# A change to a kernel

A Trainium2 kernel in raw Bass. Each change is traced through the code before it is run; then its result is given, and at the end why.

## The inputs

From the reference program:

~~~python
D_MODEL = 1024
BATCH = 1
SEQ = 128
DEPTH = 2
DEC_BATCH = 1
DEC_SEQ = 512
PAST_LEN = 128
GRID_W = 64
EPS = 1e-6
N_MOD = 6
SSD_HEADDIM = 64
SSD_HEADS = D_MODEL // SSD_HEADDIM
SSD_INNER = SSD_HEADS * SSD_HEADDIM
SSD_GROUPS = 2
SSD_STATE = 128
SSD_CONV_W = 3
SSD_CHUNK = 128
SSD_XBC = SSD_INNER + 2 * SSD_GROUPS * SSD_STATE
SC_WIDTH = D_MODEL
SC_CONV_W = 3
MIX0_IN = SSD_INNER + SSD_XBC + 2 * SSD_HEADS + 3 * SC_WIDTH
MIX0_OUT = SSD_INNER + SC_WIDTH
NA_HEAD_DIM = 64
NA_HEADS = D_MODEL // NA_HEAD_DIM
NA_INNER = NA_HEADS * NA_HEAD_DIM
NA_KH = 8
NA_KW = 16
Q_BLOCK = 128
D_FF = ((8 * D_MODEL // 3 + 255) // 256) * 256
FFN_CONV_W = 3
N_SSD_LAYERS = (DEPTH + 1) // 2
N_NA_LAYERS = DEPTH // 2
kernel_name = 'hybrid_ssd_conv_natten_prefix_dit_step'
~~~

The reference program's inputs, by name, type and shape:

~~~text
x_prompt: float32 [1, 128, 1024]
x_sample: float32 [1, 512, 1024]
state_ssd: float32 [1, 1, 2, 16, 64, 128]
cache_k: float32 [1, 1, 128, 16, 64]
cache_v: float32 [1, 1, 128, 16, 64]
c: float32 [1, 1024]
c_ctx: float32 [1024]
ada_w: float32 [2, 1024, 6144]
ada_b: float32 [2, 6144]
norm_mix_g: float32 [2, 1024]
norm_ffn_g: float32 [2, 1024]
ssd_w_in: float32 [1, 1024, 5664]
ssd_conv_w: float32 [1, 3, 1536]
ssd_conv_b: float32 [1, 1536]
ssd_dt_bias: float32 [1, 2, 16]
ssd_a_log: float32 [1, 2, 16]
ssd_d: float32 [1, 2, 16]
ssd_norm_g: float32 [1, 1024]
sc_conv_w: float32 [1, 3, 1024]
mix0_w_out: float32 [1, 2048, 1024]
na_w_qkv: float32 [1, 1024, 3072]
na_rpb: float32 [1, 16, 15, 31]
na_w_out: float32 [1, 1024, 1024]
ffn_w_gate: float32 [2, 1024, 2816]
ffn_w_up: float32 [2, 1024, 2816]
ffn_conv_w: float32 [2, 3, 2816]
ffn_w_down: float32 [2, 2816, 1024]
final_norm_g: float32 [1024]
~~~

## The kernel

This version passes the check below. Parts that the changes do not touch are left out, as marked.

~~~python
from contextlib import ExitStack, contextmanager
import concourse.bass as bass
from concourse import mybir
F32 = mybir.dt.float32
F32R = mybir.dt.float32r
I32 = mybir.dt.int32
ALU = mybir.AluOpType
ACT = mybir.ActivationFunctionType
P = 128
D = 1024
C = D // P
NCTX, NLAT = 128, 512
PAD = 4
LAT0 = NCTX + PAD
T = LAT0 + NLAT
HALF = T // 2
NB0 = HALF - LAT0
HEADS, HD, NS = 16, 64, 128
GROUPS = 2
LC = NLAT // P
NC = LC + 1
EPS = 1e-6
GRID_W = 64
ROWS = NLAT // GRID_W
QW, SPAN = 16, 32
# ... lines 26 to 30 left out
FF = 2816
FC = FF // P
FA = 12
FB = FC - FA
KINDS = 5
K_DA, K_SUM, K_DT, K_END, K_DEC = range(KINDS)
RAW, RING = 2, 4
MODS = 6
DEPTH = 2
OUT_ACT, OUT_DVE = (0, 2), (1, 3, 4)
OWN = 3
# ... lines 42 to 47 left out
MIX_SLOTS = 4 * C
OUT_SLOTS = 2 * C
QKV_SLOTS = 3 * C
NA_SLOTS = C
SLOT_IN = 0
SLOT_MIX = SLOT_IN + IN_SLOTS
SLOT_OUT = SLOT_MIX + MIX_SLOTS
FFN_SLOTS = 2 * FC + 2 * 2 * C
SLOT_FFN = [SLOT_OUT + OUT_SLOTS, SLOT_OUT + OUT_SLOTS + FFN_SLOTS + QKV_SLOTS + NA_SLOTS]
SLOT_QKV = SLOT_FFN[0] + FFN_SLOTS
SLOT_NA = SLOT_QKV + QKV_SLOTS
ALL_SLOTS = SLOT_FFN[1] + FFN_SLOTS
TILE_MIX = IN_SLOTS
TILE_OUT = TILE_MIX + MIX_SLOTS
FFN_TILES = 2 * FC + 2 * C
TILE_FFN = [TILE_OUT + C, TILE_OUT + C + FFN_TILES + QKV_SLOTS + C]
TILE_QKV = TILE_FFN[0] + FFN_TILES
TILE_NA = TILE_QKV + QKV_SLOTS
# ... lines 66 to 68 left out
R_C, R_CCTX, R_NMIX, R_NFFN, R_FIN, R_SNORM, R_CW, R_CB = 0, 8, 16, 32, 48, 56, 64, 100
R_ADAB, R_SCW = P, P + 96
R_FW = [2 * P, 3 * P]
XBC = 12
WIN = [32, 24, 8, 0]
# ... lines 74 to 78 left out
    def did(self, ins):
        ins.then_inc(self.sem, 1)
        self.n += 1
    def wait(self):
        self.eng.wait_ge(self.sem, self.base + self.n)
    def then_wait(self, ins):
        self.did(ins)
        self.wait()
    @contextmanager
    def loop(self, count, per):
        start = self.base + self.n
        with self.eng.Fori(0, count) as i:
            self.base, self.n = start + i * per, 0
            yield i
            assert self.n == per, f"steps per iteration: {self.n}"
        self.base, self.n = start + count * per, 0
def trunk(nc, x_prompt, x_sample, state_ssd, cache_k, cache_v, c, c_ctx, ada_w, ada_b, norm_mix_g, norm_ffn_g,
# ... lines 96 to 100 left out
    with ExitStack() as ctx:
# ... lines 102 to 110 left out
        act_hi = sb("act_hi", [P, C * T], F32R)
        outs_at = -(-nc.sbuf_base // 32) * 32
        act_lo = sb("act_lo", [P, C * T], F32R)
        assert nc.sbuf_base == outs_at + C * T * 4, (nc.sbuf_base, outs_at)
        ident = sb("ident", [P, P])
        ones = sb("ones", [P, P])
        eps = sb("eps", [P, 2])
# ... lines 118 to 123 stand in the diff
        csil_w = sb("csil_w", [P, C, ADA_COLS])
# ... lines 125 to 129 left out
        mod = sb("mod", [P, DEPTH * MODS, C, 2])
        scale_a = sb("scale_a", [P, C, 2])
# ... lines 132 to 135 left out
        def at(name, off, shape, dt=F32):
            n = 4
            for s in shape[1:]:
                n *= s
            assert off + n <= arena_bytes, (name, off + n, arena_bytes)
            return nc.alloc_sbuf_tensor_at(name, shape, dt, offset=at_base + off)
# ... lines 142 to 144 left out
        AFTER = X0 + CT
        ROW = 2592
# ... lines 147 to 155 left out
        rinv = at("rinv", AFTER + ROW, [P, T])
# ... lines 157 to 159 left out
        acc = at("acc", N0, [P, T])
# ... lines 161 to 166 stand in the diff
        first += [nc.alloc_sbuf_tensor_at(f"first{5 + n}", [P, C, 2 * P], F32, offset=first_lo_at + n * 2 * C * P * 4) for n in range(2)]
        xs = at("xs", 0, [P, C * T])
        xs_lo = at("xs_lo", 0, [P, C * T], F32R)
# ... lines 170 to 204 left out
        fg = [at("fg0", FA * T * 4, [P, T + 2]), at("fg1", FA * T * 4 + ROW, [P, T + 2])]
        ft = [at("ft0", FA * T * 4 + 2 * ROW, [P, T]), at("ft1", FA * T * 4 + 3 * ROW, [P, T])]
        fe = [at("fe0", FA * T * 4 + 4 * ROW, [P, T]), at("fe1", FA * T * 4 + 5 * ROW, [P, T])]
        fa = [at("fa0", FA * T * 4 + 6 * ROW, [P, T]), at("fa1", AFTER + FA * T * 4, [P, T])]
        TQ = NLAT + NCTX
        kt = at("kt", 0, [P, C * TQ])
        qt = at("qt", C * TQ * 4, [P, C * TQ])
        vwin = at("vwin", 2 * C * TQ * 4, [P, 8 * P])
# ... lines 213 to 222 left out
        bias = na("bias", [P, 2, 3, 384])
        vs = na("vs", [P, TQ])
# ... lines 225 to 238 left out
        ps = ctx.enter_context(nc.psum_tensor("ps", [P, 8, 512], F32))
        S = {n: sem(n) for n in (
# ... lines 241 to 245 left out
            "squares_ready squares_used squares_summed roots_ready token_inverse rinv_spread scaled_ready rinv_ready pool_scaled act_high "
            "act_ready x_spilled x_reloaded wdt_loaded wdt_ready dt_summed sc_ready sums_ready group_summed "
# ... lines 248 to 254 stand in the diff
        V = lambda s: ps[:, 2 * s:2 * s + 2, 0:HALF]
# ... lines 256 to 262 stand in the diff
        def rows(dram, k0, k1, col):
            return dram.rearrange("(k p) n -> p k n", p=P)[:, k0:k1, bass.ds(col, P)]
# ... lines 265 to 268 left out
        def _(sp):
# ... lines 270 to 380 left out
            for s in range(2):
                sp.wait_ge(S[f"tile_free{s}"], TILE_QKV // 2)
# ... lines 383 to 386 left out
            def window_load(hh, windows):
# ... lines 388 to 393 stand in the diff
            sp.dma_start(vc[:], cache_v[0, 0].rearrange("s h d -> s (h d)")).then_inc(S["caches_loaded"], 16)
# ... lines 395 to 419 left out
        def _(pool):
# ... lines 421 to 439 left out
            def norm(n):
                pool.wait_ge(S["rinv_ready"], n + 1)
                for q in range(C - OWN):
                    g.tensor_tensor(nx[:, q], x[:, (OWN + q) * T:(OWN + q + 1) * T], rinv[:], ALU.mult).then_inc(S["pool_scaled"], 1)
# ... lines 444 to 447 left out
                low(SLOT_IN, 0, s)
# ... lines 449 to 459 stand in the diff
            pool.wait_ge(S["x_spilled"], 32)
# ... lines 461 to 463 left out
            with pool.Fori(0, C) as i:
                for hh in range(2):
                    pool.wait_ge(S[f"win_loaded{hh}"], 128 * i + 128)
                    pool.wait_ge(S["bias_used"], 2 * i + hh + 1)
                    for t in range(3):
                        dst = bias[:, hh, t, 0:256].rearrange("p (k r c) -> p k r c", k=2, r=ROWS)
                        w = win[:, hh, :, TSTART[t]:TSTART[t] + SPAN].rearrange("p r (k c) -> p k r c", k=2)
                        m = masks[:, t, :].rearrange("p (k c) -> p k c", k=2).unsqueeze(2).broadcast_to([P, 2, ROWS, QW])
                        last = g.tensor_tensor(dst, w, m, ALU.add)
                    last.then_inc(S["bias_ready"], 1)
# ... lines 474 to 480 stand in the diff
        def chunk_of(buf, k, cols=slice(0, T)):
            return buf[:, k * T + cols.start:k * T + cols.stop]
# ... lines 483 to 489 stand in the diff
                    hi, lo = w_hi[:, s, k * P:k * P + P], w_lo[:, s, k * P:k * P + P]
                    start, stop = first and k == ks[0], last and k == ks[-1]
                    for h in range(2):
                        cols = slice(h * HALF, h * HALF + HALF)
                        out = ps[:, 2 * tset + h, 0:HALF]
                        t.matmul(out, hi, chunk_of(src_hi, k0 + k, cols), start=start, stop=False)
                        t.matmul(out, hi, chunk_of(src_lo, k0 + k, cols), start=False, stop=False)
# ... lines 497 to 502 stand in the diff
            def tile_free(tb, per, i, k):
# ... lines 504 to 514 stand in the diff
                    pe.wait_ge(S["mod_ready"], 1 + C)
                pe.wait_ge(S["squares_used"], C * (n + 1))
                token_sums(bank, P).then_inc(S["squares_summed"], 1)
# ... lines 518 to 522 left out
            def norm_spread(n):
                bank = 2 if n == 0 else 6
                pe.wait_ge(S["token_inverse"], n + 1)
                t.matmul(ps[:, bank + 1, 0:P], rinv_t[:, LC, 0:1].broadcast_to([P, P]), ident[:], start=True, stop=True
                         ).then_inc(S["rinv_spread"], 1)
# ... lines 528 to 535 stand in the diff
                    for b in range(2):
# ... lines 537 to 719 left out
            with pe.Fori(0, 2) as i:
                for q in range(ADA_STEPS):
                    pair, n = q // 2, q % 2
                    slot = SLOT_OUT + 4 * pair
                    if n == 0:
                        for k in range(2):
                            pe.wait_ge(S["low_split"], slot + k + 1 + 8 * i)
                            tile_free(TILE_OUT + 2 * pair, 4, i, k)
# ... lines 728 to 745 stand in the diff
                        for q in range(2):
# ... lines 747 to 751 left out
                            half_slot(k, (2 * m + q) % RING, range(nf // 2), f_hi, f_lo, q == 0, q == 1, k0=q * (nf // 2),
                                      before=("ffn_ready", ready - nf + q * (nf // 2) + 1) if k == 0 else None
                                      ).then_inc(S["slot_used"], 1)
# ... lines 755 to 765 left out
                    b, tb = b + 2 * C, tb + C
            def turn_out(i, k):
                m = 2 * i + k
                pe.wait_ge(S["gx_ready"], m + 1)
                pe.wait_ge(S["out_copied"], m + 1)
# ... lines 771 to 781 stand in the diff
                bank = 4 + 2 * (s % 2)
# ... lines 783 to 794 stand in the diff
                mm = t.transpose(ps[:, 4 + n // 4, (n % 4) * P:(n % 4) * P + P], kc[:, n * P:n * P + P], ident[:])
# ... lines 796 to 800 left out
            for s in range(2):
                pe.wait_ge(S[f"tile_free{s}"], TILE_NA // 2)
# ... lines 803 to 866 left out
# ... lines 867 to 875 stand in the diff
            token_sums(0, 0).then_inc(S["token_sums"], 1)
        @block.scalar
        def _(act):
            a = nc.scalar.activation
            st = Steps(act, S["act"])
            def split(b, i, s):
                act.wait_ge(S[f"raw_loaded{s % RAW}"], slot16(b, i, s))
                if not (isinstance(i, int) and b + s + 4 * i < RING):
                    act.wait_ge(S["slot_used"], b + s - RING + 1 + 4 * i)
# ... lines 885 to 893 stand in the diff
                a(eps[:, 1:2], eps[:, 0:1], ACT.Sqrt)
                act.wait_ge(S["squares_summed"], n + 1)
                a(root_t.rearrange("p n q -> p (n q)"), ps[:, bank, P:P + 2 * NC], ACT.Sqrt, scale=1.0 / D, bias=eps[:, 0:1]
# ... lines 897 to 906 stand in the diff
                scaled(n, c)
                for lo, hi, stream in STREAMS:
                    ins = a(act_hi[:, bass.ds(c * T + lo, hi - lo)], nt[:, s, lo:hi], ACT.Identity,
                            bias=mod[:].rearrange("p m c s -> p (m c s)")[:, bass.ds((shift * C + c) * 2 + stream, 1)])
                ins.then_inc(S["act_high"], 1)
            def normed_all(n, shift):
                with act.Fori(0, OWN // 2) as i:
                    for s in range(2):
                        normed(n, 2 * i + s, s, shift)
                normed(n, OWN - 1, (OWN - 1) % 2, shift)
                for q in range(C - OWN):
                    c0 = OWN + q
                    act.wait_ge(S["pool_scaled"], (C - OWN) * (n - (n > 0)) + q + 1)
                    for lo, hi, stream in STREAMS:
                        ins = a(nx[:, q, lo:hi], nx[:, q, lo:hi], ACT.Identity, scale=scale_a[:, c0, stream:stream + 1],
# ... lines 922 to 931 stand in the diff
                a(arow[:], ps[:, bank, :], ACT.Copy).then_inc(S["row_copied"], 1)
            act.wait_ge(S["par_ready"], 1)
            a(csth[:].rearrange("p s k -> p (s k)"), par[:, R_C:R_C + 2 * C], ACT.Tanh, scale=0.5).then_inc(S["csil_tanh"], 1)
# ... lines 935 to 999 left out
                    a(F(cgs[:]), V(1), ACT.Copy).then_inc(S["tile_free1"], 1)
# ... lines 1001 to 1004 left out
                    act.wait_ge(S["tile_free0"], (TILE_MIX + 4 * j0) // 2 + 2 + 2 * i)
# ... lines 1006 to 1017 left out
            act.wait_ge(S["tile_free1"], TILE_OUT // 2)
# ... lines 1019 to 1028 left out
            def only_splits(b, count):
                with act.Fori(0, count) as i:
                    for s in range(4):
                        split(b + 4, i, s)
            def tiles_added(n, b, tb, last_slot, splits):
                def turn(i, splits):
                    for s in range(4):
                        if splits:
                            split(b + 4, i, s)
# ... lines 1038 to 1044 stand in the diff
                                  ).then_inc(S["gx_ready"], 1)
# ... lines 1046 to 1051 left out
            def out_turn(i, pair):
                b = SLOT_OUT + 4 + 4 * pair
                for s in range(2):
                    split(b, 2 * i, s)
# ... lines 1056 to 1064 stand in the diff
            def ffn(lay):
                b, tb = SLOT_FFN[lay], TILE_FFN[lay]
                f = lay * FC
# ... lines 1068 to 1081 stand in the diff
                    tb += 2 * nf
                    if f0 == 0:
                        only_splits(b, C // 2)
# ... lines 1085 to 1093 stand in the diff
                for h in range(2):
                    ins = a(vtok[:, 4 * h:4 * h + 4, bass.ds((4 * i + s) * P, P)],
                            ps[:, 4 + 2 * (s % 2) + h, :].rearrange("p (w n) -> p w n", w=4), ACT.Copy)
                ins.then_inc(S["v_taken"], 1)
            with act.Fori(0, 2) as i:
                for s in range(4):
                    split(SLOT_QKV + 4, i, s)
# ... lines 1101 to 1117 stand in the diff
                act.wait_ge(S["scores_taken"], 10 * i + u + 3)
# ... lines 1119 to 1153 left out
            act.dma_start(new_k[0, 0].rearrange("s h d -> s (h d)"), kc[:]).then_inc(S["k_stored"], 16)
# ... lines 1155 to 1164 stand in the diff
            a(root_t.rearrange("p n q -> p (n q)"), ps[:, 0, 0:2 * NC], ACT.Sqrt, scale=1.0 / D, bias=eps[:, 0:1]
              ).then_inc(S["token_roots"], 1)
            act.wait_ge(S["token_roots"], 2)
            for n in OUT_ACT:
                st.then_wait(a(outs[:, n, :], outs[:, n, :], ACT.Copy, scale=rinv_t[:, n, 0:1]))
# ... lines 1170 to 1172 left out
        def _(dve):
# ... lines 1174 to 1176 left out
            def used(b, i, s):
                dve.wait_ge(S["slot_used"], b + s + 1 + 4 * i)
            def bcast(ap, axis, shape):
                return ap.unsqueeze(axis).broadcast_to(shape)
# ... lines 1181 to 1197 left out
            def add_squares(n, c0):
                dve.wait_ge(S["squares_ready"], C * n + c0 + 1)
                if not (n == 0 and isinstance(c0, int) and c0 == 0):
                    dve.wait_ge(S["squares_used"], C * n + c0)
                tt(acc[:], acc[:], sq[:], ALU.add).then_inc(S["squares_used"], 1)
# ... lines 1203 to 1215 left out
            st.then_wait(ts(qf[:, 3:4], qf[:, 0:1], float(QW // 2), None, ALU.min))
            kcf, dist, ok = (qf[:, 4 + n * SPAN:4 + (n + 1) * SPAN] for n in range(3))
            for n, last_col in enumerate((31.0, 31.0, 23.0)):
                st.then_wait(ts(dist, kcf, qf[:, 1 + n:2 + n], -1.0, ALU.add, ALU.mult))
                st.then_wait(ts(dist, dist, last_col, None, ALU.add))
                st.then_wait(ts(ok, dist, 0.0, None, ALU.is_ge))
                st.then_wait(stt(masks[:, n, :], dist, float(QW - 1), ok, ALU.is_le, ALU.mult))
# ... lines 1223 to 1230 stand in the diff
            st.then_wait(tt(mod[:, 0:2].rearrange("p m c s -> p (m c) s"), ps[:, 5, 0:4 * C].rearrange("p (m s) -> p m s", s=2),
# ... lines 1232 to 1236 left out
            ins.then_inc(S["mod_ready"], 1)
            def norm_times(src, c0, s, gain):
                if gain is None:
                    for lo, hi, stream in STREAMS:
                        ins = stt(nt[:, s, lo:hi], src[:, bass.ds(c0 * T + lo, hi - lo)],
                                  scale_a[:].rearrange("p c s -> p (c s)")[:, bass.ds(2 * c0 + stream, 1)], rinv[:, lo:hi], ALU.mult, ALU.mult)
# ... lines 1243 to 1248 stand in the diff
                    for dst in (act_hi, act_lo):
                        st.did(v.tensor_copy(dst[:].rearrange("p (c t) -> p c t", c=C)[:, :, NCTX:LAT0],
                                             zeros[:].rearrange("p (c t) -> p c t", c=C)))
                if n > 1:
                    inverse(n)
                else:
                    st.wait()
# ... lines 1256 to 1429 left out
                    stt(F(zs[:]), F(zs[:]), 1.0, V(0), ALU.add, ALU.mult).then_inc(S["tile_free0"], 1)
# ... lines 1431 to 1445 left out
                    dve.wait_ge(S["tile_free1"], tb // 2 + 1 + 2 * i)
                    tt(F(gpad[:, 1:T + 1]), V(0), F(cgs[:]), ALU.mult).then_inc(S["tile_free0"], 1)
# ... lines 1448 to 1460 left out
                    tt(F(yb[:, bass.ds(j * T, T)]), V(1), F(cgs[:]), ALU.mult).then_inc(S["tile_free1"], 1)
# ... lines 1462 to 1472 left out
            def residual(slots, k, m, sec, n=None):
                dve.wait_ge(S["slot_used"], slots)
                for bank, lo, hi, col0, stream in PIECES:
                    dst = x[:, bass.ds(m * T + col0, hi - lo)]
                    gate = mod[:].rearrange("p m c s -> p (m c s)")[:, bass.ds(2 * (sec * C + m) + stream, 1)]
                    ins = stt(dst, ps[:, 2 * k + bank, lo:hi], gate, dst, ALU.mult, ALU.add)
                ins.then_inc(S[f"tile_free{k}"], 1)
# ... lines 1480 to 1514 stand in the diff
                                down(i, m)
# ... lines 1516 to 1524 left out
                    b, tb = b + 2 * C, tb + C
            def copy_out(i, k):
                m = 2 * i + k
# ... lines 1528 to 1558 stand in the diff
            dve.sem_inc(S["scores_taken"], 2)
            dve.sem_inc(S["pt_ready"], 2)
            dve.sem_inc(S["o_ready"], 2)
# ... lines 1562 to 1567 stand in the diff
            def queries(i, h):
# ... lines 1569 to 1571 left out
                v.tensor_copy(qz[hp, h, NLAT:TQ], qt[hp, bass.ds(i * TQ + NLAT, NCTX)]).then_inc(S["q_taken"], 1)
# ... lines 1573 to 1624 left out
            outputs_low(C - 1)
# ... lines 1626 to 1636 stand in the diff
            v.reciprocal(rinv_t, root_t).then_inc(S["token_roots"], 1)
            dve.wait_ge(S["token_roots"], 2)
            for n in OUT_DVE:
                ts(outs[:, n, :], outs[:, n, :], rinv_t[:, n, 0:1], None, ALU.mult).then_inc(S["out_scaled"], 1)
# ... lines 1641 to 1659 left out
~~~

## The check

Each version is built for the chip and then run in the instruction-level simulator with its race detector on. The run must end, and the outputs must be finite and agree with the reference within bounds. A version can fail by a data race, a semaphore race, a deadlock, NaN or inf, wrong values, a read of memory that it has not written, or a refusal by the build. The simulator fills memory that was never written with NaN and refuses most reads of bytes that still belong to an earlier tile. The race detector takes semaphore waits and drains, with what follows from them, as order. Queue order serves between TensorE's matmuls and transposes, except in the row-tile case below; on another engine it does not order a compute instruction's write after an earlier compute instruction's read, whatever the distance. It also counts as data races, when nothing orders them, two engines on one PSUM bank and 32-partition quadrant, reads included; two matmuls from different row tiles of one tiling mode into one bank and quadrant; and two Pool instructions in which different Q7 cores both read or both write the same 16 partitions, the cores being counted from each operand's start partition. A wait on an engine's compute instruction covers its earlier compute instructions. Most reads of SBUF or PSUM bytes last written under another tensor's name are refused, padding included.

## Change 1, to the kernel above

~~~diff
--- before.py
+++ after.py
@@ -118,6 +118,10 @@
         zeros = sb("zeros", [P, C * PAD])
         tri_at = -(-nc.sbuf_base // 32) * 32
         tri = sb("tri", [P, 4, P])
+        pads = nc.alloc_sbuf_tensor_at("pads", [P, 2, C, PAD], F32R, offset=tri_at)
+        wsum = nc.alloc_sbuf_tensor_at("wsum", [P, FC], F32, offset=tri_at + 256)
+        gb = nc.alloc_sbuf_tensor_at("gb", [P, 2, 2], F32, offset=tri_at + 352)
+        wb = nc.alloc_sbuf_tensor_at("wb", [P, 2, 2], F32, offset=tri_at + 384)
         par = sb("par", [P, 4 * P])
         halfw = sb("halfw", [P, 48])
         csil = sb("csil", [P, C, 2])
@@ -161,6 +165,7 @@
         sq = at("sq", N0 + ROW, [P, T])
         arow = at("arow", N0 + ROW, [P, ADA_N])
         frow = at("frow", 0, [2, 2 * D])
+        spread = at("spread", 118752, [P, T])
         first_at = [2 * CT, AFTER + 4 * ROW, AFTER + 4 * ROW + 8192, AFTER + 4 * ROW + 16384,
                     (arena_bytes - 2 * D * 4) // 32 * 32]
         first = [at(f"first{n}", o, [P, C, 2 * P]) for n, o in enumerate(first_at)]
@@ -248,7 +253,7 @@
             "group_ready prep_ready xtok_ready xtok_taken ctok_ready ctok_taken rows_ready rows_exp seg_ready "
             "seg_exp m_ready hf_ready hf_taken hb_ready hb_taken y_ready cstate_ready cstate_taken cstate_stored "
             "h0_loaded gate_tanh csil_tanh sums_exp dt_exp a_exp wdt_high yb_high xin_ready conv_scaled conv_ready "
-            "conv_tanh ffn_conv ffn_gelu ffn_ready ffn_high yb_ready q_taken v_windowed v_transposed v_taken "
+            "conv_tanh scale_ready act_free ffn_mid ffn_up ffn_conv ffn_gelu ffn_ready ffn_high yb_ready q_taken v_windowed v_transposed v_taken "
             "caches_loaded kc_transposed kc_ready attn_copied scores_ready scores_taken probs_ready pt_ready "
             "pt_copied o_ready o_taken o_transposed o_high o_low win_loaded0 win_loaded1 bias_ready bias_used "
             "gx_ready gx_turned out_copied token_sums token_roots out_scaled stored k_stored dve act pool").split()}
@@ -256,7 +261,9 @@
         F = lambda a: a.rearrange("p (b n) -> p b n", b=2)
         PIECES = [(0, 0, NCTX, 0, 1), (0, LAT0, HALF, LAT0, 0), (1, 0, HALF, HALF, 0)]
         STREAMS = [(0, NCTX, 1), (LAT0, T, 0)]
-        SCALED = [0, OWN, OWN + C, 2 * OWN + C, 3 * OWN + C]
+        HALVES = [(0, NCTX + PAD // 2), (NCTX + PAD // 2, T)]
+        SCALED = [0, OWN]
+        DEFERRED = {2: (3, 4, R_NFFN), 3: (MODS, MODS + 1, R_NMIX + C), 4: (MODS + 3, MODS + 4, R_NFFN + C)}
         block = ctx.enter_context(nc.Block())
         def slot16(b, i, s):
             return 16 * ((b + s) // RAW + 1) + 16 * (4 // RAW) * i
@@ -388,6 +395,7 @@
                 for r in range(ROWS):
                     sp.dma_start(win[QW * r:QW * r + QW, hh], windows[r]).then_inc(S[f"win_loaded{hh}"], 16)
             sp.wait_ge(S["act_ready"], 4 * C)
+            sp.wait_ge(S["squares_summed"], 4)
             sp.wait_ge(S["x_spilled"], 32)
             sp.wait_ge(S["table_stored"], 16)
             sp.dma_start(kc[:], cache_k[0, 0].rearrange("s h d -> s (h d)")).then_inc(S["caches_loaded"], 16)
@@ -449,11 +457,9 @@
             with pool.Fori(0, SLOT_FFN[0] // 4) as i:
                 for s in range(4):
                     low(SLOT_IN + 4, i, s)
-            norm(2)
             with pool.Fori(0, (SLOT_QKV - SLOT_FFN[0]) // 4) as i:
                 for s in range(4):
                     low(SLOT_FFN[0] + 4, i, s)
-            norm(3)
             with pool.Fori(0, (SLOT_NA - SLOT_QKV) // 4 - 1) as i:
                 for s in range(4):
                     low(SLOT_QKV + 4, i, s)
@@ -474,7 +480,6 @@
             with pool.Fori(0, NA_SLOTS // 4) as i:
                 for s in range(4):
                     low(SLOT_NA + 4, i, s)
-            norm(4)
             with pool.Fori(0, (ALL_SLOTS - SLOT_FFN[1]) // 4 - 1) as i:
                 for s in range(4):
                     low(SLOT_FFN[1] + 4, i, s)
@@ -483,7 +488,7 @@
         @block.tensor
         def _(pe):
             t = nc.tensor
-            def half_slot(tset, s, ks, src_hi, src_lo, first, last, k0=0, before=None):
+            def half_slot(tset, s, ks, src_hi, src_lo, first, last, k0=0, before=None, frees=False):
                 for k in ks:
                     if before is not None:
                         pe.wait_ge(S[before[0]], before[1] + k)
@@ -497,6 +502,8 @@
                     for h in range(2):
                         cols = slice(h * HALF, h * HALF + HALF)
                         mm = t.matmul(ps[:, 2 * tset + h, 0:HALF], lo, chunk_of(src_hi, k0 + k, cols), start=False, stop=stop)
+                    if frees and not stop:
+                        mm.then_inc(S["act_free"], 1)
                 return mm
             def slot_ready(b, i, s):
                 pe.wait_ge(S["low_split"], b + s + 1 + 4 * i)
@@ -504,11 +511,17 @@
                 n = tb + k
                 if not (isinstance(i, int) and n + per * i < 2):
                     pe.wait_ge(S[f"tile_free{k % 2}"], n // 2 + (per // 2) * i)
-            def whole_tile(b, i, s, tb, per, k, norm=None):
+            def whole_tile(b, i, s, tb, per, k, norm=None, frees=False, between=None):
                 slot_ready(b, i, s)
                 tile_free(tb, per, i, k)
-                before = ("act_ready", C * norm + 1) if norm is not None and s == 0 else None
-                half_slot(k % 2, s, range(C), act_hi, act_lo, True, True, before=before).then_inc(S["slot_used"], 1)
+                before = ("act_ready", C * norm + 1) if norm is not None else None
+                if between is None:
+                    mm = half_slot(k % 2, s, range(C), act_hi, act_lo, True, True, before=before, frees=frees)
+                else:
+                    half_slot(k % 2, s, range(C // 2), act_hi, act_lo, True, False, before=before)
+                    between()
+                    mm = half_slot(k % 2, s, range(C // 2, C), act_hi, act_lo, False, True, before=before)
+                mm.then_inc(S["slot_used"], 1)
             def norm_stats(n):
                 bank = 3 if n == 0 else 7
                 if n == 1:
@@ -528,8 +541,13 @@
                 for q in range(LC):
                     mm = t.matmul(ps[:, bank, q * P:q * P + P], rinv_t[:, q, 0:1].broadcast_to([P, P]), ident[:], start=True, stop=True)
                 mm.then_inc(S["rinv_spread"], 1)
-            def act_ready(n):
-                pe.wait_ge(S["act_ready"], n)
+            def first_tiles(n, b, tb, after=None):
+                for s in range(4):
+                    whole_tile(b, 0, s, tb, 4, s, norm=n if s == 0 else None, between=(lambda: norm_spread(n)) if s == 1 else None)
+                    if s == 0:
+                        norm_stats(n)
+                    if after is not None:
+                        after(s)
             def ada_step(bank, step, q):
                 pe.wait_ge(S["ada_loaded"], 16 * step + 16)
                 for k in range(2):
@@ -728,18 +746,21 @@
                             half_slot(k, k, range(C), act_hi, yb_lo, True, False, before=("yb_ready", 1)).then_inc(S["slot_used"], 1)
                             ada_step(5, ADA_STEPS * C + 2 * pair + k + ADA_STEPS * i, 2 * pair + k)
                     pe.wait_ge(S["low_split"], slot + 2 + n + 1 + 8 * i)
-                    half_slot(n, 2 + n, range(C // 2), act_lo, xs_lo, False, False, before=("act_ready", C + 1))
+                    half_slot(n, 2 + n, range(C // 2), act_lo, xs_lo, False, False, before=("act_ready", C + 1), frees=n == 1)
                     if q == ADA_STEPS - 2:
                         pe.wait_ge(S["row_copied"], C + 1 + i)
                         pe.wait_ge(S["mod_ready"], 1 + C + i)
                         ada_columns(4, 0)
-                    half_slot(n, 2 + n, range(C // 2, C), act_lo, xs_lo, False, True, before=("act_ready", C + 1)).then_inc(S["slot_used"], 1)
+                    half_slot(n, 2 + n, range(C // 2, C), act_lo, xs_lo, False, True, before=("act_ready", C + 1), frees=n == 1
+                              ).then_inc(S["slot_used"], 1)
             def ffn(lay):
                 b, tb, ready = SLOT_FFN[lay], TILE_FFN[lay], lay * FC
                 for f0, nf in FPARTS:
-                    with pe.Fori(0, nf // 2) as i:
+                    if f0 == 0:
+                        first_tiles((2, 4)[lay], b, tb)
+                    with pe.Fori(1 if f0 == 0 else 0, nf // 2) as i:
                         for s in range(4):
-                            whole_tile(b, i, s, tb, 4, s, norm=(2, 4)[lay] if f0 == 0 else None)
+                            whole_tile(b, i, s, tb, 4, s)
                     b, tb, ready = b + 2 * nf, tb + 2 * nf, ready + nf
                     def down_tile(i, m, between=None):
                         k = m % 2
@@ -771,11 +792,7 @@
                 for n in range(LC):
                     t.transpose(ps[:, 4 + k, n * P:n * P + P], gx[:, k, LAT0 + n * P:LAT0 + n * P + P], ident[:])
                 t.transpose(ps[:, 6 + k, 0:P], gx[:, k, 0:NCTX], ident[:]).then_inc(S["gx_turned"], 1)
-            norm_stats(2)
-            norm_spread(2)
             ffn(0)
-            norm_stats(3)
-            norm_spread(3)
             def v_windows(i, s):
                 pe.wait_ge(S["v_windowed"], 4 * i + s + 1)
                 pe.wait_ge(S["v_taken"], 4 * i + s + 1)
@@ -783,12 +800,13 @@
                 for w in range(8):
                     mm = t.transpose(ps[:, bank + w // 4, (w % 4) * P:(w % 4) * P + P], vwin[:, w * P:w * P + P], ident[:])
                 mm.then_inc(S["v_transposed"], 1)
-            with pe.Fori(0, 2) as i:
-                for s in range(4):
-                    whole_tile(SLOT_QKV, i, s, TILE_QKV, 4, s, norm=3)
-                    if s > 0:
-                        v_windows(i, s - 1)
-                v_windows(i, 3)
+            first_tiles(3, SLOT_QKV, TILE_QKV, after=lambda s: v_windows(0, s - 1) if s > 0 else None)
+            v_windows(0, 3)
+            for s in range(4):
+                whole_tile(SLOT_QKV, 1, s, TILE_QKV, 4, s)
+                if s > 0:
+                    v_windows(1, s - 1)
+            v_windows(1, 3)
             pe.wait_ge(S["caches_loaded"], 32)
             pe.wait_ge(S["v_taken"], 2 + C)
             for n in range(C):
@@ -867,9 +885,7 @@
             pe.wait_ge(S["o_low"], C + 1)
             for part in range(2):
                 for s in range(4):
-                    whole_tile(SLOT_NA + 4 * part, 0, s, TILE_NA + 4 * part, 4, s)
-            norm_stats(4)
-            norm_spread(4)
+                    whole_tile(SLOT_NA + 4 * part, 0, s, TILE_NA + 4 * part, 4, s, frees=4 * part + s == C - 1)
             ffn(1)
             pe.wait_ge(S["squares_used"], 6 * C)
             pe.wait_ge(S["tile_free0"], (TILE_FFN[1] + FFN_TILES) // 2)
@@ -885,9 +901,11 @@
                 a(w_hi[:, s], raw[:, s % RAW], ACT.Copy).then_inc(S["high_split"], 1)
             def used(b, i, s):
                 act.wait_ge(S["slot_used"], b + s + 1 + 4 * i)
-            def square(n, src, c):
+            def square(n, src, c, first=None):
                 if not (n == 0 and isinstance(c, int) and c == 0):
                     act.wait_ge(S["squares_used"], C * n + c)
+                if first is not None:
+                    first(n, c)
                 a(sq[:], src[:, bass.ds(c * T, T)], ACT.Square).then_inc(S["squares_ready"], 1)
             def root(n):
                 bank = 3 if n == 0 else 7
@@ -897,10 +915,18 @@
                   ).then_inc(S["roots_ready"], 1)
             def inverse(n):
                 bank = 2 if n == 0 else 6
+                dst = spread if n in DEFERRED else rinv
                 act.wait_ge(S["rinv_spread"], 2 * n + 1)
-                a(rinv[:, 0:NCTX], ps[:, bank + 1, 0:P], ACT.Copy)
+                a(dst[:, 0:NCTX], ps[:, bank + 1, 0:P], ACT.Copy)
                 act.wait_ge(S["rinv_spread"], 2 * n + 2)
-                a(rinv[:, LAT0:T], ps[:, bank, :], ACT.Copy).then_inc(S["rinv_ready"], 1)
+                a(dst[:, LAT0:T], ps[:, bank, :], ACT.Copy).then_inc(S["rinv_ready"], 1)
+            def scaled_high(n, c):
+                if isinstance(c, int) and c == 0 or not isinstance(c, int):
+                    act.wait_ge(S["scale_ready"], n - 1)
+                for lo, hi, stream in STREAMS:
+                    ins = a(act_hi[:, bass.ds(c * T + lo, hi - lo)], x[:, bass.ds(c * T + lo, hi - lo)], ACT.Copy,
+                            scale=scale_a[:].rearrange("p c s -> p (c s)")[:, bass.ds(2 * c + stream, 1)])
+                ins.then_inc(S["act_high"], 1)
             def scaled(n, c):
                 act.wait_ge(S["scaled_ready"], SCALED[n] + 1 + c)
             def normed(n, c, s, shift):
@@ -922,10 +948,9 @@
                                 bias=mod[:, shift, c0, stream:stream + 1])
                     st.then_wait(ins)
                     a(act_hi[:, c0 * T:c0 * T + T], nx[:, q], ACT.Copy).then_inc(S["act_high"], 1)
-            def norm(n, shift):
+            def late_inverse(n):
                 root(n)
                 inverse(n)
-                normed_all(n, shift)
             def copy_row(bank, steps, squared):
                 act.wait_ge(S["ada_used"], steps)
                 act.wait_ge(S["squares_used"], squared)
@@ -1038,7 +1063,7 @@
                         if s in last_slot:
                             k = last_slot.index(s)
                             act.wait_ge(S[f"tile_free{k}"], tb // 2 + 1 + i)
-                            square(n, x, 2 * i + k)
+                            square(n, x, 2 * i + k, first=scaled_high if n == 3 else None)
                             if n == 5:
                                 act.wait_ge(S["gx_turned"], 2 * i + k + 1)
                                 a(gx[:, k], x[:, bass.ds((2 * i + k) * T, T)], ACT.Copy, scale=par[:, bass.ds(R_FIN + k + 2 * i, 1)]
@@ -1056,9 +1081,16 @@
                 if pair == 1:
                     copy_row(5, ADA_STEPS * (C + 1) + ADA_STEPS * i, 2 * C + 2 + 4 * i)
                 for k in range(2):
+                    m = 2 * pair + k + 4 * i
                     split(b, 2 * i, 2 + k)
+                    if m == C - 2:
+                        act.wait_ge(S["slot_used"], SLOT_OUT + OUT_SLOTS - 2)
+                        for c0 in range(C - 2):
+                            scaled_high(2, c0)
                     act.wait_ge(S[f"tile_free{k}"], TILE_OUT // 2 + pair + 1 + 2 * i)
-                    square(2, x, 2 * pair + k + 4 * i)
+                    if m >= C - 2:
+                        scaled_high(2, m)
+                    square(2, x, m)
             for i in range(2):
                 for pair in range(2):
                     out_turn(i, pair)
@@ -1068,14 +1100,16 @@
                 for f0, nf in FPARTS:
                     with act.Fori(0, nf // 2) as i:
                         for k in range(2):
-                            used(b, i, 2 * k)
+                            n = f + f0 + k + 1 + 2 * i
+                            act.wait_ge(S["tile_free0"], (tb + 2 * k) // 2 + 1 + 2 * i)
                             w1 = par[:, bass.ds(R_FW[lay] + FC + f0 + k + 2 * i, 1)]
-                            a(F(ft[k][:]), V(0), ACT.Copy, scale=w1)
-                            a(F(fg[k][:, 1:T + 1]), V(0), ACT.Copy).then_inc(S["tile_free0"], 1)
+                            a(ft[k][:], fg[k][:, 1:T + 1], ACT.Copy, scale=w1).then_inc(S["ffn_mid"], 1)
                             split(b + 4, i, 2 * k)
-                            act.wait_ge(S["ffn_conv"], f + f0 + k + 1 + 2 * i)
-                            a(fe[k][:], ft[k][:], ACT.Gelu_apprx_tanh).then_inc(S["ffn_gelu"], 1)
-                            act.wait_ge(S["tile_free1"], (tb + 2 * k) // 2 + 1 + 2 * i)
+                            act.wait_ge(S["ffn_conv"], n)
+                            for stream, (lo, hi) in enumerate(HALVES):
+                                ins = a(fe[k][:, lo:hi], ft[k][:, lo:hi], ACT.Gelu_apprx_tanh, bias=gb[:, k, stream:stream + 1])
+                            ins.then_inc(S["ffn_gelu"], 1)
+                            act.wait_ge(S["ffn_up"], n)
                             a(f_hi[:, bass.ds((2 * i + k) * T, T)], fa[k][:], ACT.Copy).then_inc(S["ffn_high"], 1)
                             split(b + 4, i, 2 * k + 1)
                     b += 2 * nf
@@ -1085,9 +1119,9 @@
                     else:
                         tiles_added(3 + 2 * lay, b, tb, [1, 3], b + 2 * C < ALL_SLOTS)
                     b, tb = b + 2 * C, tb + C
-            norm(2, 3)
+            late_inverse(2)
             ffn(0)
-            norm(3, MODS)
+            late_inverse(3)
             act.sem_inc(S["v_taken"], 2)
             def v_taken(i, s):
                 act.wait_ge(S["v_transposed"], 4 * i + s + 1)
@@ -1101,17 +1135,7 @@
                     v_taken(i, s)
             act.wait_ge(S["kc_transposed"], 1)
             a(kct[:].rearrange("p (b n) -> p b n", b=2), ps[:, 4:6, :], ACT.Copy).then_inc(S["kc_ready"], 1)
-            only_splits(SLOT_QKV + C, 2)
-            with act.Fori(0, 2) as i:
-                for s in range(4):
-                    used(SLOT_QKV + 2 * C, i, s)
-                    q0 = (4 * i + s) * TQ
-                    scale = HD ** -0.5
-                    a(qt[:, bass.ds(q0 + NLAT, NCTX)], ps[:, 2 * (s % 2), 0:NCTX], ACT.Copy, scale=scale)
-                    a(qt[:, bass.ds(q0, NB0)], ps[:, 2 * (s % 2), LAT0:HALF], ACT.Copy, scale=scale)
-                    a(qt[:, bass.ds(q0 + NB0, HALF)], ps[:, 2 * (s % 2) + 1, 0:HALF], ACT.Copy, scale=scale
-                      ).then_inc(S[f"tile_free{s % 2}"], 1)
-                    split(SLOT_QKV + 2 * C + 4, i, s)
+            only_splits(SLOT_QKV + C, 4)
             act.sem_inc(S["probs_ready"], 2)
             act.sem_inc(S["pt_copied"], 2)
             def probs(i, u):
@@ -1155,10 +1179,17 @@
             act.wait_ge(S["k_stored"], 32)
             for part in range(2):
                 for s in range(4):
+                    m = 4 * part + s
                     split(SLOT_NA + 4 * part + 4, 0, s)
-                    act.wait_ge(S[f"tile_free{s % 2}"], (TILE_NA + 4 * part + s) // 2 + 1)
-                    square(4, x, 4 * part + s)
-            norm(4, MODS + 3)
+                    if m == C - 1:
+                        for c0 in range(C - 1):
+                            act.wait_ge(S["act_free"], 4 * (C - 1) + c0 + 1)
+                            scaled_high(4, c0)
+                    act.wait_ge(S[f"tile_free{s % 2}"], (TILE_NA + m) // 2 + 1)
+                    if m == C - 1:
+                        scaled_high(4, m)
+                    square(4, x, m)
+            late_inverse(4)
             ffn(1)
             a(eps[:, 1:2], eps[:, 0:1], ACT.Sqrt)
             act.wait_ge(S["token_sums"], 1)
@@ -1223,8 +1254,11 @@
                 ins = ts(masks[:, n, :], masks[:, n, :], 1.0, BIG, ALU.subtract, ALU.mult)
                 st.did(ins)
             def inverse(n):
-                st.did(v.memset(rinv[:, NCTX:LAT0], 0.0))
+                if n not in DEFERRED:
+                    st.did(v.memset(rinv[:, NCTX:LAT0], 0.0))
                 dve.wait_ge(S["roots_ready"], n + 1)
+                if n in DEFERRED:
+                    st.then_wait(v.memset(spread[:, NCTX:LAT0], -1.0))
                 v.reciprocal(rinv_t, root_t).then_inc(S["token_inverse"], 1)
             inverse(0)
             dve.wait_ge(S["first_turned"], C // 2)
@@ -1243,6 +1277,22 @@
                 else:
                     ins = stt(nt[:, s], src[:, bass.ds(c0 * T, T)], par[:, bass.ds(gain + c0, 1)], rinv[:], ALU.mult, ALU.mult)
                 ins.then_inc(S["scaled_ready"], 1)
+            def deferred_start(n):
+                shift, sec, gain = DEFERRED[n]
+                stt(scale_a[:], mod[:, sec], 1.0, bcast(par[:, gain:gain + C], 2, [P, C, 2]), ALU.add, ALU.mult).then_inc(S["scale_ready"], 1)
+                st.then_wait(v.memset(pads[:].bitcast(F32), 0.0))
+                st.then_wait(v.tensor_copy(pads[:, 0, :, 0:PAD:PAD - 1], mod[:, shift, :, ::-1]))
+                st.then_wait(tt(pads[:, 1, :, 0:PAD:PAD - 1], mod[:, shift, :, ::-1], pads[:, 0, :, 0:PAD:PAD - 1], ALU.subtract))
+            def deferred_low(n, c):
+                dve.wait_ge(S["act_high"], C * n + 1 + c)
+                if isinstance(c, int):
+                    for q, dst in enumerate((act_hi, act_lo)):
+                        v.tensor_copy(dst[:, c * T + NCTX:c * T + LAT0], pads[:, q, c, :])
+                for lo, hi, stream in STREAMS:
+                    cols = bass.ds(c * T + lo, hi - lo)
+                    ins = stt(act_lo[:, cols], x[:, cols], scale_a[:].rearrange("p c s -> p (c s)")[:, bass.ds(2 * c + stream, 1)],
+                              act_hi[:, cols], ALU.mult, ALU.subtract)
+                ins.then_inc(S["act_ready"], 1)
             def norm_start(n, sec=None, gain=None):
                 if sec is not None:
                     st.did(stt(scale_a[:], mod[:, sec], 1.0, bcast(par[:, gain:gain + C], 2, [P, C, 2]), ALU.add, ALU.mult))
@@ -1480,35 +1530,62 @@
                 if n is not None:
                     add_squares(n, m)
             dve.wait_ge(S["x_reloaded"], 16)
-            with dve.Fori(0, 2) as i:
+            deferred_start(2)
+            for i in range(2):
                 for pair in range(2):
                     if pair == 1:
                         dve.wait_ge(S["mod_turned"], C + 1 + i)
                         modulation((SECS - 2) * C + C * i, ps[:, 4, 0:2 * C])
                     for k in range(2):
-                        residual(SLOT_OUT + 4 * pair + 3 + k + 8 * i, k, 2 * pair + k + 4 * i, 2, 2)
+                        m = 2 * pair + k + 4 * i
+                        residual(SLOT_OUT + 4 * pair + 3 + k + 8 * i, k, m, 2, 2 if m < C - 1 else None)
+                        if m == C - 2:
+                            for c0 in range(C - 1):
+                                dve.wait_ge(S["act_free"], 3 * (C - 1) + c0 + 1)
+                                deferred_low(2, c0)
+            deferred_low(2, C - 1)
+            add_squares(2, C - 1)
             def ffn(lay):
                 b, tb, f = SLOT_FFN[lay], TILE_FFN[lay], lay * FC
-                for k in range(2):
-                    st.did(v.memset(fg[k][:, 0:1], 0.0))
-                    st.did(v.memset(fg[k][:, T + 1:T + 2], 0.0))
+                st.then_wait(tt(wsum[:], par[:, R_FW[lay]:R_FW[lay] + FC], par[:, R_FW[lay] + FC:R_FW[lay] + 2 * FC], ALU.add))
+                st.did(stt(wsum[:], wsum[:], -1.0, par[:, R_FW[lay] + 2 * FC:R_FW[lay] + 3 * FC], ALU.mult, ALU.subtract))
+                inverse((2, 4)[lay])
                 new_sum()
+                dve.wait_ge(S["rinv_ready"], (3, 5)[lay])
                 for f0, nf in FPARTS:
-                    with st.loop(nf // 2, 2) as i:
+                    with st.loop(nf // 2, 6) as i:
                         for k in range(2):
                             n = f + f0 + k + 1 + 2 * i
+                            edges = fg[k][:, NCTX + 1:LAT0 + 1:PAD - 1]
+                            used(b, i, 2 * k)
+                            tt(F(fg[k][:, 1:T + 1]), V(0), F(spread[:]), ALU.mult).then_inc(S["tile_free0"], 1)
                             dve.wait_ge(S["tile_free0"], (tb + 2 * k) // 2 + 1 + 2 * i)
+                            st.did(v.tensor_copy(fg[k][:, 0:T + 2:T + 1], edges))
+                            st.then_wait(ts(gb[:, k, :], edges, wsum[:, bass.ds(f0 + k + 2 * i, 1)], None, ALU.mult))
+                            dve.wait_ge(S["ffn_mid"], n)
                             w = R_FW[lay] + f0 + k + 2 * i
                             conv(par, w, w + 2 * FC, T, fg[k], ft[k]).then_inc(S["ffn_conv"], 1)
                             used(b, i, 2 * k + 1)
                             dve.wait_ge(S["ffn_gelu"], n)
-                            tt(F(fa[k][:]), V(1), F(fe[k][:]), ALU.mult).then_inc(S["tile_free1"], 1)
+                            tt(F(ft[k][:]), V(1), F(spread[:]), ALU.mult).then_inc(S["tile_free1"], 1)
+                            dve.wait_ge(S["tile_free1"], (tb + 2 * k) // 2 + 1 + 2 * i)
+                            for lo, hi, stream in ((0, NCTX + PAD // 2, NCTX), (NCTX + PAD // 2, T, LAT0 - 1)):
+                                ins = stt(fa[k][:, lo:hi], ft[k][:, lo:hi], ft[k][:, stream:stream + 1], fe[k][:, lo:hi], ALU.subtract, ALU.mult)
+                            ins.then_inc(S["ffn_up"], 1)
                             dve.wait_ge(S["ffn_high"], n)
                             cols = bass.ds((2 * i + k) * T, T)
                             tt(f_lo[:, cols], fa[k][:], f_hi[:, cols], ALU.subtract).then_inc(S["ffn_ready"], 1)
                     b, tb = b + 2 * nf, tb + 2 * nf
                     def down(i, m):
-                        residual(b + 2 * m + 2 + 4 * i, m % 2, 2 * i + m, lay * MODS + 5, 3 + 2 * lay if f0 > 0 else None)
+                        stats = 3 + 2 * lay if f0 > 0 else None
+                        residual(b + 2 * m + 2 + 4 * i, m % 2, 2 * i + m, lay * MODS + 5, stats if stats != 3 else None)
+                        if stats == 3:
+                            deferred_low(3, 2 * i + m)
+                            add_squares(3, 2 * i + m)
+                    if f0 > 0 and lay == 0:
+                        deferred_start(3)
+                        for q, dst in enumerate((act_hi, act_lo)):
+                            st.then_wait(v.tensor_copy(dst[:].rearrange("p (c t) -> p c t", c=C)[:, :, NCTX:LAT0], pads[:, q]))
                     if f0 == 0 or lay == 0:
                         with dve.Fori(0, C // 2) as i:
                             for m in range(2):
@@ -1528,31 +1605,41 @@
                 dve.wait_ge(S["gx_turned"], m + 3)
                 v.tensor_copy(outs[:, 0:LC, bass.ds(m * P, P)], ps[:, 4 + k, :].rearrange("p (c n) -> p c n", c=LC))
                 v.tensor_copy(outs[:, LC, bass.ds(m * P, P)], ps[:, 6 + k, 0:P]).then_inc(S["out_copied"], 1)
-            norm_start(2, 4, R_NFFN)
-            norm(2, x, act_hi, act_lo, shift=3)
             ffn(0)
-            norm_start(3, MODS + 1, R_NMIX + C)
-            norm(3, x, act_hi, act_lo, shift=MODS)
-            def reversed_tokens(dst, off, k):
-                v.tensor_copy(dst[:, bass.ds(off, HALF)], ps[:, 2 * k + 1, HALF - 1::-1][:, 0:HALF])
-                v.tensor_copy(dst[:, bass.ds(off + HALF, NB0)], ps[:, 2 * k, HALF - 1:LAT0 - 1:-1])
-                return v.tensor_copy(dst[:, bass.ds(off + NLAT, NCTX)], ps[:, 2 * k, 0:NCTX])
+            inverse(3)
+            def take(k, dst, off, lat, pieces):
+                v.tensor_copy(wb[:, k, :], ps[:, 2 * k, NCTX:LAT0:PAD - 1])
+                for bank, lo, hi, col0, at_ in pieces:
+                    src, by = ps[:, 2 * k + bank, lo:hi], spread[:, col0:col0 + hi - lo]
+                    if lat and bank + lo > 0:
+                        src, by = ps[:, 2 * k + bank, hi - 1::-1][:, 0:hi - lo], spread[:, col0 + hi - lo - 1:col0 - 1:-1]
+                    ins = tt(dst[:, bass.ds(off + at_, hi - lo)], src, by, ALU.mult)
+                ins.then_inc(S[f"tile_free{k}"], 1)
+            REVERSED = [(1, 0, HALF, HALF, 0), (0, LAT0, HALF, LAT0, HALF), (0, 0, NCTX, 0, NLAT)]
+            FORWARD = [(0, LAT0, HALF, LAT0, 0), (1, 0, HALF, HALF, NB0), (0, 0, NCTX, 0, NLAT)]
             dve.wait_ge(S["x_spilled"], 32)
+            dve.wait_ge(S["rinv_ready"], 4)
             with dve.Fori(0, 2) as i:
                 for s in range(4):
+                    k = s % 2
                     used(SLOT_QKV, i, s)
-                    reversed_tokens(vs, 0, s % 2).then_inc(S[f"tile_free{s % 2}"], 1)
-                    dve.wait_ge(S[f"tile_free{s % 2}"], (TILE_QKV + s) // 2 + 1 + 2 * i)
+                    take(k, vs, 0, True, REVERSED)
+                    dve.wait_ge(S[f"tile_free{k}"], (TILE_QKV + s) // 2 + 1 + 2 * i)
                     dve.wait_ge(S["v_taken"], 4 * i + s + 2)
                     flat = vs[:, 0:NLAT]
                     windows = bass.AP(tensor=flat.tensor, offset=flat.offset, ap=[flat.ap[0], [8, 7], [GRID_W, ROWS], [1, QW]])
-                    v.tensor_copy(vwin[:, 0:7 * P].rearrange("p (w r c) -> p w r c", w=7, r=ROWS), windows)
-                    v.tensor_copy(vwin[:, 7 * P:8 * P], vs[:, NLAT:TQ]).then_inc(S["v_windowed"], 1)
+                    ts(vwin[:, 0:7 * P].rearrange("p (w r c) -> p w r c", w=7, r=ROWS), windows, wb[:, k, 1:2], None, ALU.add)
+                    ts(vwin[:, 7 * P:8 * P], vs[:, NLAT:TQ], wb[:, k, 0:1], None, ALU.add).then_inc(S["v_windowed"], 1)
                     dve.wait_ge(S["v_windowed"], 4 * i + s + 1)
             with dve.Fori(0, 2) as i:
                 for s in range(4):
+                    k, off = s % 2, (4 * i + s) * TQ
                     used(SLOT_QKV + C, i, s)
-                    reversed_tokens(kt, (4 * i + s) * TQ, s % 2).then_inc(S[f"tile_free{s % 2}"], 1)
+                    take(k, kt, off, True, REVERSED)
+                    dve.wait_ge(S[f"tile_free{k}"], (TILE_QKV + C + s) // 2 + 1 + 2 * i)
+                    for lo, hi, stream in ((0, NLAT, 1), (NLAT, TQ, 0)):
+                        cols = bass.ds(off + lo, hi - lo)
+                        ts(kt[:, cols], kt[:, cols], wb[:, k, stream:stream + 1], None, ALU.add)
             dve.wait_ge(S["x_spilled"], 32)
             v.memset(bias[:].rearrange("p h t n -> p (h t) n")[:, :, 256:384], 0.0).then_inc(S["attn_copied"], 1)
             dve.sem_inc(S["bias_used"], 2)
@@ -1562,6 +1649,16 @@
             dve.sem_inc(S["o_taken"], 2)
             dve.sem_inc(S["o_low"], 1)
             st.then_wait(v.memset(qz[:], 0.0))
+            with st.loop(2, 8) as i:
+                for s in range(4):
+                    k, off = s % 2, (4 * i + s) * TQ
+                    used(SLOT_QKV + 2 * C, i, s)
+                    take(k, qt, off, False, FORWARD)
+                    dve.wait_ge(S[f"tile_free{k}"], (TILE_QKV + 2 * C + s) // 2 + 1 + 2 * i)
+                    for lo, hi, stream in ((0, NLAT, 1), (NLAT, TQ, 0)):
+                        cols = bass.ds(off + lo, hi - lo)
+                        st.did(ts(qt[:, cols], qt[:, cols], wb[:, k, stream:stream + 1], HD ** -0.5, ALU.add, ALU.mult))
+            st.wait()
             for s in range(2):
                 dve.wait_ge(S[f"tile_free{s}"], TILE_NA // 2)
             dve.wait_ge(S["kc_ready"], 1)
@@ -1626,11 +1723,14 @@
             dve.wait_ge(S["x_reloaded"], 32)
             dve.wait_ge(S["k_stored"], 32)
             new_sum()
-            for part in range(2):
-                for s in range(4):
-                    residual(SLOT_NA + 4 * part + s + 1, s % 2, 4 * part + s, MODS + 2, 4)
-            norm_start(4, MODS + 4, R_NFFN + C)
-            norm(4, x, act_hi, act_lo, shift=MODS + 3)
+            deferred_start(4)
+            for m in range(C):
+                residual(SLOT_NA + m + 1, m % 2, m, MODS + 2, 4 if m < C - 1 else None)
+                if m == C - 2:
+                    for c0 in range(C - 1):
+                        deferred_low(4, c0)
+            deferred_low(4, C - 1)
+            add_squares(4, C - 1)
             ffn(1)
             dve.wait_ge(S["out_copied"], C + 2)
             dve.wait_ge(S["token_roots"], 1)
~~~

### Trace

1. The hunks in order.
- New SBUF names `pads`, `wsum`, `gb`, `wb` alias `tri` from `tri_at`: 256, 88, 16 and 16 bytes at offsets 0, 256, 352, 384.
- `spread` is placed at arena offset 118752, [P, T].
- New semaphores are `scale_ready`, `act_free`, `ffn_mid`, `ffn_up`. `SCALED` shrinks to two entries; `HALVES` and `DEFERRED` are new.
- SP waits for `squares_summed` 4 before the cache loads. Pool loses `norm(2)`, `norm(3)`, `norm(4)`.
- PE gains `first_tiles`, `frees`, and statistics between tiles.
- ACT gains `scaled_high` and a rewritten FFN turn; its q copies go.
- DVE gains `deferred_start`, `deferred_low`, the scaling by `spread`, `take`, and the q loop.

2. Sizes. T = 132 + 512 = 644 and HALF = 322. `pads` is 2·8·4·4 = 256 bytes, `wsum` 22·4 = 88 ending at 344, `gb` 352 to 368, `wb` 384 to 400. `tri` is 2048 bytes, so all fit. `tri` serves the SSD, before `deferred_start(2)`, which is queued on DVE after `x_reloaded`. Does a late reader of `tri` race the `pads` memset? `x_reloaded` follows the end of the mixer, and DVE has consumed PE products made after the SSD.

3. `spread` occupies 118752 to 121328. `fg0` starts at FA·T·4 = 30912; the row of `fe1` ends 30912 + 6·2592 = 46464, and `fa0` follows. `fa1` is at AFTER + 30912. The arena map of X0, CT and N0 is left out, so its overlap with `nt`, `sq` or `bias` cannot be formed. 118752 is a multiple of 32. The chosen constant and the added SP wait for `squares_summed` 4 indicate that kc overlaps the norm scratch. That wait protects `sq` and `acc` from the cache load: the fourth sum, n = 3, closes after `squares_used` 32.

4. Counts of `act_free`. Each `frees` call increments for k where `not stop`. In the mixer output, n == 1, first half range(4), last=False: 4 increments; second half k = 4..7, stop at 7: 3. That is 7 per odd step. `ADA_STEPS` appears to be 4 (q = pair·2 + n over pair 0,1), so q = 1, 3 per i, two trips: 28 in all. DVE waits 3·7 + c0 + 1 = 22..28. NA: one tile of frees gives 7, so 29..35; ACT waits 4·7 + c0 + 1 = 29..35. The counts agree.

5. ACT `scaled_high(2, c0)` for c0 0..5 writes `act_hi` while the last output tile reads what? The mixer reads `act_hi` with `yb_lo` for slots 0 and 1, and slots 2 and 3 use `act_lo, xs_lo`. In those, src_hi is `act_lo`, which is read with hi and lo weights. So `act_hi` is last read by the k-half slots before. ACT waits `slot_used` ≥ SLOT_OUT + 14. Per pair the order of `slot_used` is slot 0, slot 1, slot 2, slot 3; the last pair's slots 12, 13 bring 14. Hence all `act_hi` reads are over. `act_lo` is read through slot 15, and DVE waits `act_free` per chunk. Chunk 7 has no act_free, but `deferred_low(2, 7)` follows residual(m = 7), which waits all 16 slots. This closes.

6. Does the order of ACT and DVE there deadlock? DVE at m = 6: residual 6 with squares 6, so it needs ACT square(6). ACT at m = 6: waits slot_used 14, scales 0..5 after `scale_ready` 1 (n − 1 = 1), waits tile_free0 from residual 6, scales 6, waits squares_used 16 + 6, squares 6. Residual 6 precedes DVE's add_squares 6. DVE then does deferred_low 0..6, needing act_high 17 + c. Earlier act_high counts: norms 0 and 1 give 16. It closes; each m ≤ 6 chunk exists. Then residual 7, ACT scales 7 and squares 7, DVE lows 7 and adds.

7. x reads against x writes: chunks 0..5 of x are read by ACT after the tile_free of m ≤ 5, which ACT waited in earlier turns. The next write of x is in down of the FFN, after PE has consumed act_ready, which covers ACT. Scale for chunks uses `scale_a` written at `deferred_start`; old readers of `scale_a` were norm 0 on ACT and DVE, covered through act_high. DVE's own read of `scale_a`, in `deferred_low`, follows a wait for act_high, which rests on scale_ready.

8. `deferred_start`: `tt(pads[:,1...], mod, pads[:,0...], subtract)` has fp32 and F32R operands. `tensor_copy` puts mod into columns 0 and 3 reversed: column 0 = stream 1 (context), column 3 = stream 0 (latent). Here `0:PAD:PAD-1` gives 0 and 3. Matmul output at NCTX is then W·shift of the context, and at LAT0−1 the latent shift. `spread` holds −1 in the pad columns, so fg there = −shift product; `up` subtracts ft at NCTX or LAT0−1, hence adds the shift. Signs agree.

9. Conv edges. fg's out-of-range tokens must be zero in true terms, that is −W·shift in shiftless terms; `edges` at fg columns NCTX+1 and LAT0 are token columns 128 and 131, holding −shift. Context's right neighbour, column 128, already holds −shift; latent's left neighbour, 131, likewise. Outer columns 0 and T+1 copy the edges: column 0 gets the context one, T+1 the latent one. The bias is shift·(w0+w1+w2): `wsum` = −(w0+w1) − w2, times −shift, is right. `conv` takes w and w+2FC plus ft = w1·mid; no parameter bias shows.

10. `wsum` reuse: `wb` and `gb` are separate. Semaphores in the FFN loop: DVE writes `fg` from V(0), increments tile_free0, then waits its own count, so edges read landed data. ACT reads `fg[k]` after tile_free0; `tensor_copy` writes only columns 0 and T+1, which ACT's 1:T+1 does not read. Steps are counted per k: did, then_wait, and conv's contribution is hidden; `per` 6 for two k is 3 per k, so conv supplies one. Formerly per 2, one per k: consistent.

11. WAR on `fg[k]` next trip: ACT's read is covered by DVE's `ffn_mid` wait; conv's own read of `fg` is same-engine DVE, followed by ACT's gelu then `ffn_gelu`, which rests on ffn_conv. `ft[k]` is overwritten by DVE after `ffn_gelu`: ACT's read done. ACT rewrites `ft[k]` next trip after tile_free0, whose DVE instruction comes after ffn_high waits; the `ffn_up` reader stt is covered by ACT's wait on ffn_up. `gb[k]` rewrite follows ffn_gelu. `fe` rewrite follows ffn_up. `fa` is rewritten by DVE after ACT's ffn_high; its own read by the f_lo subtract precedes by one k-trip, as a DVE write after a DVE read: next trip it waits ffn_gelu, and ACT waits nothing on ffn_ready. A wait on an engine's later compute instruction covers its earlier compute ones: tile_free1's self-wait covers the subtract. Good.

12. ACT's FFN no longer waits `slot_used` directly before reading; it no longer reads PSUM there. The split waits ring slots itself.

13. `spread` inverse: ACT writes 0:128 and 132:644, DVE memsets the pads after roots_ready with then_wait. For n = 3, does ACT overwrite `spread` while DVE's FFN(0) still reads it? The spread matmul for n = 3 follows `token_inverse`, issued by DVE after them. For the memset between a DVE read and a DVE write: roots_ready rests on squares from DVE, covered.

14. PE `first_tiles` deadlock: whole_tile s = 0 goes to tset 0, banks 0–1; norm_stats uses bank 7, spread bank 6. s = 1 half, then norm_spread, while DVE waits root and reciprocal, ACT root. Tile s = 2 needs tile_free0, which DVE issues after rinv_ready. `before` chunk 7 for s = 0 needs act_ready 8(n)+8, i.e. C·norm+1+k = 24 for n = 2. Norms 0, 1 supply 16, deferred 8. It closes. For ffn tiles s = 2, 3 with no trip 1 conflict: `pe.Fori(1, …)` uses i values from 1, consistent.

15. Are banks 6 and 7 free at norm_stats? For n = 3 in QKV, v_windows(0,0) uses bank 4 or 6 (s odd) after s = 1: v_windows(0,1) comes after tile 2. ACT's `inverse(3)` reads banks 6, 7 before; bank 6 transposes wait v_taken 2, which the initial sem_inc of 2 satisfies. And v_windowed needs DVE, which waits for `rinv_ready` 4. Closed. For n = 4, bank 6–7 users in attention precede o_low.

16. act overwrite for n = 3: `scaled_high(3, c)` writes `act_hi` in the down tiles of FFN(0) while PE reads f_hi; act_hi's last readers, up tiles, end before. ACT's square in a loop has c non-int: waits squares_used first, then scale_ready 2. DVE: residual, deferred_low waits act_high 24+1+c, add_squares. The pads of `act` are copied by DVE after `deferred_start(3)`, after all up tiles. ACT order: wait tile_free, squares_used, scaled_high, square. No cycle. `scaled_high` sharing columns with pad copies: disjoint.

17. For n = 4, `act_hi` held attention outputs; ACT waits act_free for chunks 0..6, and chunk 7 after the last tile_free. In DVE, `deferred_low(4, c0)` writes `act_lo` chunk c0 after act_high, which rests on act_free: PE's final increment for k follows lo·hi matmuls, after the hi·src_lo ones. Closed. DVE's deferred_low m = 6 needs act_high chunk 6, which ACT produces before square(7) but after split and tile_free of 6, and add_squares(6) needs square(6). No cycle. Residual 7 waits slot NA+8; PE does not wait on act writers. Closed.

18. `take`: `wb[k]` copied from PSUM, read later by `ts` on DVE as a pointer scalar, after a wait on tile_free of a later instruction, which covers it. Its next rewrite is after a self-wait. Reversed slice of spread, latent (1): columns col0+321 down to col0−1 = 321: fine; (0, LAT0): col0 132, stop 131. PSUM `hi−1::-1` [0:hi−lo] is right. The sign: `wb` holds +shift product, added. q: (q·rinv + shift)·scale is right. `vs` rewritten after windows read: waits v_windowed. For `kt`, `kt[:, cols]` in place, disjoint otherwise; its PE readers follow attention waits on later DVE counts. For q, `st.loop(2, 8)` counts 8. `queries` reads after `st.wait`.

19. `only_splits(SLOT_QKV + C, 4)` covers the removed two split loops: 2 trips before plus 2. PE's tile_free for q now comes from DVE with equal totals. ACT's `probs_ready` proceeds earlier than q, but needs scores. Does `qt` or `kt` share bytes with `spread`? kt, qt and vwin end at 2·8·640·4 + 4096 = 45056, far below 118752. The `bias` and `vs` placements are hidden; Pool writes `bias` only after DVE's `bias_used`, now incremented before the q loop reads `spread`. If `bias` (9216 bytes... with window and masks) overlapped 118752, a race would follow, but its offset is unprinted.

20. Forecast: the printed waits close every access tried. The riskiest is ACT's `scaled_high(4, c0)` overwriting chunks still read by the last NA tile, closed by `act_free` 29..35. Residual risk lies in the unseen arena map around `spread`, and in the small-tensor aliasing of `tri`. The change is forecast to pass.

Verdict before the run: it passes the check (chance of passing: 66 in 100).

### Result

The version passed the check. It also gave the right result on a Trainium2 chip.

## Why change 1 passed

A near version read memory that it had not written, or went out of bounds:

~~~text
RuntimeError: Attempt to read data for sbuf tensor act_hi (id: 9) accessed memory that's potentially conflicting with
  - act_both_49 (line 115, 
~~~

From that version to this one:

~~~diff
--- before.py
+++ after.py
@@ -113,5 +113,4 @@
         act_lo = sb("act_lo", [P, C * T], F32R)
         assert nc.sbuf_base == outs_at + C * T * 4, (nc.sbuf_base, outs_at)
-        act_both = nc.alloc_sbuf_tensor_at("act_both", [P, 2, C, T], F32R, offset=outs_at - C * T * 4)
         ident = sb("ident", [P, P])
         ones = sb("ones", [P, P])
@@ -1283,10 +1282,11 @@
                 stt(scale_a[:], mod[:, sec], 1.0, bcast(par[:, gain:gain + C], 2, [P, C, 2]), ALU.add, ALU.mult).then_inc(S["scale_ready"], 1)
                 st.then_wait(v.memset(pads[:].bitcast(F32), 0.0))
-                st.then_wait(v.tensor_copy(pads[:, 0, :, 0:PAD:PAD - 1], mod[:, shift]))
-                st.then_wait(tt(pads[:, 1, :, 0:PAD:PAD - 1], mod[:, shift], pads[:, 0, :, 0:PAD:PAD - 1], ALU.subtract))
+                st.then_wait(v.tensor_copy(pads[:, 0, :, 0:PAD:PAD - 1], mod[:, shift, :, ::-1]))
+                st.then_wait(tt(pads[:, 1, :, 0:PAD:PAD - 1], mod[:, shift, :, ::-1], pads[:, 0, :, 0:PAD:PAD - 1], ALU.subtract))
             def deferred_low(n, c):
                 dve.wait_ge(S["act_high"], C * n + 1 + c)
                 if isinstance(c, int):
-                    v.tensor_copy(act_both[:, :, c, NCTX:LAT0], pads[:, :, c, :])
+                    for q, dst in enumerate((act_hi, act_lo)):
+                        v.tensor_copy(dst[:, c * T + NCTX:c * T + LAT0], pads[:, q, c, :])
                 for lo, hi, stream in STREAMS:
                     cols = bass.ds(c * T + lo, hi - lo)
@@ -1585,5 +1585,6 @@
                     if f0 > 0 and lay == 0:
                         deferred_start(3)
-                        st.then_wait(v.tensor_copy(act_both[:, :, :, NCTX:LAT0], pads[:]))
+                        for q, dst in enumerate((act_hi, act_lo)):
+                            st.then_wait(v.tensor_copy(dst[:].rearrange("p (c t) -> p c t", c=C)[:, :, NCTX:LAT0], pads[:, q]))
                     if f0 == 0 or lay == 0:
                         with dve.Fori(0, C // 2) as i:
~~~

The most exposed access is the pad columns of `act_hi` and `act_lo`. The scaled writes cover only `STREAMS`, while the matmuls read all of 0 to T under those two names. Of the four columns from NCTX to LAT0, the first and the last now carry the shift, and the two between are zero. All four are filled by `v.tensor_copy(dst[:, c * T + NCTX:c * T + LAT0], pads[:, q, c, :])`, with `dst` running over `(act_hi, act_lo)`, and for norm 3 by the copy after `deferred_start(3)`.

The near version wrote the same bytes through `act_both`, laid over both tensors. Its message refuses a read of `act_hi` that conflicts with `act_both_49`; the reading instruction is not named, and is likely a matmul. The rule is the check's own: most reads of bytes last written under another tensor's name are refused, padding included.

`pads`, `wsum`, `gb` and `wb` lie over `tri`, but each is written under its own name before it is read.

The same diff adds `mod[:, shift, :, ::-1]`, which puts stream 1, the context in `STREAMS`, at column NCTX and stream 0 at LAT0−1. `gb` and `wb` need that order. The unreversed copy would likely have given wrong values.

The trace in hindsight. The forecast was right. Step 14 is incomplete: for these norms `norm_spread` writes bank 7 as well as bank 6, through `ps[:, bank + 1, 0:P]`; step 15 counts both banks, and no conclusion changes. Steps 8 and 9 decided the values: columns 0 and 3 of `pads` carry streams 1 and 0, and the −1 in `spread` turns the subtraction into adding the shift. Steps 4 to 6 and 17 recount correctly: `act_free` 22 to 28 and 29 to 35, `act_high` from 17 for norm 2.

Step 16 mentions the pad copies only for their order and their disjoint columns; no step tests the name under which they are written, which is where the near version failed. Step 4 guessed `ADA_STEPS` as 4; steps 2, 3, 15 and 19 leaned on left-out lines. The pass settles, for this build, the doubts on `spread` against the arena, `bias` against the q loop, and the reuse of `tri`.

To carry over. When a change starts to put data into padding columns, check under which tensor's name the padding is written and under which it is read, and that the column order matches the stream order its readers expect.
